# Resource ownership and entry point of the whole-network kernel: semaphores, PSUM banks, the DRAM spill tensor and the build function

A Trainium2 kernel in raw Bass, reviewed for correctness before it was run.

## The reference

~~~python
import jax, jax.numpy as jnp
from jax import lax
import numpy as np
D_MODEL = 1024
BATCH = 1
SEQ = 512
DEPTH = 2
HEAD_DIM = 64
N_Q_A = 16
N_KV_A = 2
GROUP_A = N_Q_A // N_KV_A
WINDOW = 128
BLOCK = 128
N_H_B = 16
ROT_DIM = HEAD_DIM // 4
ROPE_THETA = 500000.0
D_FF = -(-8 * D_MODEL // (3 * 256)) * 256
N_MIXERS = 2
N_A = (DEPTH + 1) // 2
N_B = DEPTH // 2
QKV_A = (N_Q_A + 2 * N_KV_A) * HEAD_DIM
QKV_B = 3 * N_H_B * HEAD_DIM
EPS = 1e-6
def rmsnorm(x, gain):
    xf = x.astype(jnp.float32)
    y = xf * lax.rsqrt(jnp.mean(xf * xf, axis=-1, keepdims=True) + EPS)
    return (y * gain.astype(jnp.float32)).astype(x.dtype)
def partial_rope(x, positions):
    half = ROT_DIM // 2
    inv_freq = jnp.power(jnp.float32(ROPE_THETA), -jnp.arange(half, dtype=jnp.float32) * 2.0 / ROT_DIM)
    ang = positions.astype(jnp.float32)[:, :, None, None] * inv_freq
    cos, sin = jnp.cos(ang), jnp.sin(ang)
    xr = x[..., :ROT_DIM].astype(jnp.float32)
    x1, x2 = xr[..., :half], xr[..., half:]
    rot = jnp.concatenate([x1 * cos - x2 * sin, x2 * cos + x1 * sin], axis=-1).astype(x.dtype)
    return jnp.concatenate([rot, x[..., ROT_DIM:]], axis=-1)
def sliding_window_sink_attention(h, positions, w_qkv, q_gain, k_gain, sinks, w_o):
    B, S, _ = h.shape
    qkv = h @ w_qkv
    q, k, v = jnp.split(qkv, [N_Q_A * HEAD_DIM, (N_Q_A + N_KV_A) * HEAD_DIM], axis=-1)
    q = q.reshape(B, S, N_Q_A, HEAD_DIM)
    k = k.reshape(B, S, N_KV_A, HEAD_DIM)
    v = v.reshape(B, S, N_KV_A, HEAD_DIM)
    q = partial_rope(rmsnorm(q, q_gain), positions)
    k = partial_rope(rmsnorm(k, k_gain), positions)
    q = q.reshape(B, S, N_KV_A, GROUP_A, HEAD_DIM)
    pad = jnp.zeros((B, BLOCK, N_KV_A, HEAD_DIM), k.dtype)
    kp = jnp.concatenate([pad, k], axis=1)
    vp = jnp.concatenate([pad, v], axis=1)
    scale = HEAD_DIM ** -0.5
    q_idx = jnp.arange(BLOCK)[:, None] + BLOCK
    k_idx = jnp.arange(2 * BLOCK)[None, :]
    rel = q_idx - k_idx
    band = (rel >= 0) & (rel < WINDOW)
    sink_logit = sinks.astype(jnp.float32).reshape(1, N_KV_A, GROUP_A, 1, 1)
    def block_fn(i):
        start = i * BLOCK
        qb = lax.dynamic_slice_in_dim(q, start, BLOCK, axis=1)
        kb = lax.dynamic_slice_in_dim(kp, start, 2 * BLOCK, axis=1)
        vb = lax.dynamic_slice_in_dim(vp, start, 2 * BLOCK, axis=1)
        s = jnp.einsum('bqkgd,bskd->bkgqs', qb, kb).astype(jnp.float32) * scale
        valid = band & (start - BLOCK + k_idx >= 0)
        s = jnp.where(valid, s, -jnp.inf)
        sink_col = jnp.broadcast_to(sink_logit, s.shape[:-1] + (1,))
        p = jax.nn.softmax(jnp.concatenate([s, sink_col], axis=-1), axis=-1)[..., :-1]
        o = jnp.einsum('bkgqs,bskd->bqkgd', p.astype(vb.dtype), vb)
        return o.reshape(B, BLOCK, N_Q_A * HEAD_DIM)
    out = lax.map(block_fn, jnp.arange(S // BLOCK))
    out = jnp.moveaxis(out, 0, 1).reshape(B, S, N_Q_A * HEAD_DIM)
    return out @ w_o
def stick_breaking_attention(h, w_qkv, w_o):
    B, S, _ = h.shape
    qkv = h @ w_qkv
    q, k, v = jnp.split(qkv, 3, axis=-1)
    q = q.reshape(B, S, N_H_B, HEAD_DIM)
    k = k.reshape(B, S, N_H_B, HEAD_DIM)
    v = v.reshape(B, S, N_H_B, HEAD_DIM)
    scale = HEAD_DIM ** -0.5
    k_idx = jnp.arange(S)[None, :]
    def block_fn(i):
        start = i * BLOCK
        qb = lax.dynamic_slice_in_dim(q, start, BLOCK, axis=1)
        z = jnp.einsum('bqhd,bshd->bhqs', qb, k).astype(jnp.float32) * scale
        t_idx = start + jnp.arange(BLOCK)[:, None]
        strict = k_idx < t_idx
        log_beta = jax.nn.log_sigmoid(z)
        log_one_minus = jnp.where(strict, jax.nn.log_sigmoid(-z), 0.0)
        rc = lax.cumsum(log_one_minus, axis=3, reverse=True)
        after = jnp.pad(rc[..., 1:], ((0, 0), (0, 0), (0, 0), (0, 1)))
        a = jnp.where(strict, jnp.exp(log_beta + after), 0.0)
        o = jnp.einsum('bhqs,bshd->bqhd', a.astype(v.dtype), v)
        return o.reshape(B, BLOCK, N_H_B * HEAD_DIM)
    out = lax.map(block_fn, jnp.arange(S // BLOCK))
    out = jnp.moveaxis(out, 0, 1).reshape(B, S, N_H_B * HEAD_DIM)
    return out @ w_o
def swiglu(h, w_gate, w_up, w_down):
    return (jax.nn.silu(h @ w_gate) * (h @ w_up)) @ w_down
def first_inputs(seed: int = 0) -> dict:
    key = jax.random.key(seed)
    ks = jax.random.split(key, 20)
    f32 = jnp.float32
    nrm = lambda k, shape, s: jax.random.normal(k, shape, f32) * s
    x = jax.random.normal(ks[0], (BATCH, SEQ, D_MODEL), f32)
    c = jax.random.normal(ks[1], (BATCH, D_MODEL), f32)
    offset = jax.random.randint(ks[2], (BATCH, 1), 0, 4096, dtype=jnp.int32)
    positions = offset + jnp.arange(SEQ, dtype=jnp.int32)[None, :]
    return {
        'x': x,
        'c': c,
        'positions': positions,
        'ada_w': nrm(ks[3], (DEPTH, D_MODEL, 6 * D_MODEL), 0.5 * D_MODEL ** -0.5),
        'ada_b': nrm(ks[4], (DEPTH, 6 * D_MODEL), 0.01),
        'norm1_g': 1.0 + nrm(ks[5], (DEPTH, D_MODEL), 0.05),
        'norm2_g': 1.0 + nrm(ks[6], (DEPTH, D_MODEL), 0.05),
        'wqkv_a': nrm(ks[7], (N_A, D_MODEL, QKV_A), D_MODEL ** -0.5),
        'q_norm_a': 1.0 + nrm(ks[8], (N_A, HEAD_DIM), 0.05),
        'k_norm_a': 1.0 + nrm(ks[9], (N_A, HEAD_DIM), 0.05),
        'sinks_a': nrm(ks[10], (N_A, N_Q_A), 1.0),
        'wo_a': nrm(ks[11], (N_A, N_Q_A * HEAD_DIM, D_MODEL), (N_Q_A * HEAD_DIM) ** -0.5),
        'wqkv_b': nrm(ks[12], (N_B, D_MODEL, QKV_B), D_MODEL ** -0.5),
        'wo_b': nrm(ks[13], (N_B, N_H_B * HEAD_DIM, D_MODEL), (N_H_B * HEAD_DIM) ** -0.5),
        'w_gate': nrm(ks[14], (DEPTH, D_MODEL, D_FF), D_MODEL ** -0.5),
        'w_up': nrm(ks[15], (DEPTH, D_MODEL, D_FF), D_MODEL ** -0.5),
        'w_down': nrm(ks[16], (DEPTH, D_FF, D_MODEL), D_FF ** -0.5),
    }
def first_block(x, c, positions, ada_w, ada_b, norm1_g, norm2_g, wqkv_a, q_norm_a, k_norm_a,
              sinks_a, wo_a, wqkv_b, wo_b, w_gate, w_up, w_down):
    cond = jax.nn.silu(c)
    for i in range(DEPTH):
        mod = (cond @ ada_w[i] + ada_b[i])[:, None, :]
        sh1, sc1, g1, sh2, sc2, g2 = jnp.split(mod, 6, axis=-1)
        h = rmsnorm(x, norm1_g[i]) * (1.0 + sc1) + sh1
        j = i // N_MIXERS
        if i % N_MIXERS == 0:
            y = sliding_window_sink_attention(h, positions, wqkv_a[j], q_norm_a[j], k_norm_a[j],
                                              sinks_a[j], wo_a[j])
        else:
            y = stick_breaking_attention(h, wqkv_b[j], wo_b[j])
        x = x + g1 * y
        h = rmsnorm(x, norm2_g[i]) * (1.0 + sc2) + sh2
        x = x + g2 * swiglu(h, w_gate[i], w_up[i], w_down[i])
    return x
DEPTH_2 = 1
D_CONV = D_MODEL
CONV_A_WIDTH = 3
EXPAND = 2
D_INNER = EXPAND * D_MODEL
N_HEADS = D_INNER // HEAD_DIM
N_GROUPS = 4
D_STATE = 128
SSD_CONV_WIDTH = 4
CHUNK = 128
D_XBC = D_INNER + 2 * N_GROUPS * D_STATE
D_FF_2 = 2816
FFN_CONV_WIDTH = 3
N_IN = 2 * D_MODEL + 3 * D_CONV + D_INNER + D_XBC + N_HEADS
EPS_2 = 1e-5
DT_MIN = 1e-3
DT_MAX = 1e-1
def rmsnorm_2(x, w):
    xf = x.astype(jnp.float32)
    y = xf * lax.rsqrt(jnp.mean(xf * xf, axis=-1, keepdims=True) + EPS_2)
    return (y * w.astype(jnp.float32)).astype(x.dtype)
def causal_dwconv(x, w):
    k, c = w.shape
    return lax.conv_general_dilated(
        x, w[:, None, :].astype(x.dtype), window_strides=(1,), padding=[(k - 1, 0)],
        dimension_numbers=("NWC", "WIO", "NWC"), feature_group_count=c)
def ssd_chunked_scan(xh, dt, a, bmat, cmat):
    b, s, h, p = xh.shape
    g, n = bmat.shape[-2:]
    j = h // g
    c = s // CHUNK
    x_ = (xh.astype(jnp.float32) * dt[..., None]).reshape(b, c, CHUNK, g, j, p)
    log_a = jnp.moveaxis((dt * a).reshape(b, c, CHUNK, g, j), 2, -1)
    bc = bmat.astype(jnp.float32).reshape(b, c, CHUNK, g, n)
    cc = cmat.astype(jnp.float32).reshape(b, c, CHUNK, g, n)
    a_cum = jnp.cumsum(log_a, axis=-1)
    causal = jnp.tril(jnp.ones((CHUNK, CHUNK), dtype=bool))
    seg = a_cum[..., :, None] - a_cum[..., None, :]
    decay_in = jnp.exp(jnp.where(causal, seg, -jnp.inf))
    cb = jnp.einsum("bclgn,bcsgn->bcgls", cc, bc)
    y_diag = jnp.einsum("bcgjls,bcsgjp->bclgjp", cb[:, :, :, None] * decay_in, x_)
    decay_to_end = jnp.exp(a_cum[..., -1:] - a_cum)
    states = jnp.einsum("bclgn,bcgjl,bclgjp->bcgjpn", bc, decay_to_end, x_)
    chunk_decay = jnp.exp(a_cum[..., -1])
    def step(carry, inp):
        st, dec = inp
        return carry * dec[..., None, None] + st, carry
    init = jnp.zeros((b, g, j, p, n), jnp.float32)
    _, prev = lax.scan(step, init, (jnp.moveaxis(states, 1, 0), jnp.moveaxis(chunk_decay, 1, 0)))
    prev = jnp.moveaxis(prev, 0, 1)
    y_off = jnp.einsum("bclgn,bcgjpn,bcgjl->bclgjp", cc, prev, jnp.exp(a_cum))
    return (y_diag + y_off).reshape(b, s, h, p)
def gated_group_rmsnorm(y, z, w):
    bsz, s, d = y.shape
    yf = (y.astype(jnp.float32) * jax.nn.silu(z.astype(jnp.float32))).reshape(bsz, s, N_GROUPS, d // N_GROUPS)
    yf = yf * lax.rsqrt(jnp.mean(yf * yf, axis=-1, keepdims=True) + EPS_2)
    return (yf.reshape(bsz, s, d) * w.astype(jnp.float32)).astype(y.dtype)
def hybrid_mixer(u, w_in, conv_a_w, w_a_out, ssd_conv_w, ssd_conv_b, dt_bias, a_log,
                 d_skip, ssd_norm_w, w_s_out, w_o):
    bsz, s, _ = u.shape
    proj = u @ w_in
    sizes = [D_MODEL, D_MODEL, D_CONV, D_CONV, D_CONV, D_INNER, D_XBC, N_HEADS]
    offsets = np.cumsum(sizes)[:-1].tolist()
    gate_a, gate_s, b_a, c_a, v_a, z, xbc, dt_raw = jnp.split(proj, offsets, axis=-1)
    y_a = (b_a * causal_dwconv(c_a * v_a, conv_a_w)) @ w_a_out
    xbc = jax.nn.silu(causal_dwconv(xbc, ssd_conv_w) + ssd_conv_b)
    xs, bs, cs = jnp.split(xbc, [D_INNER, D_INNER + N_GROUPS * D_STATE], axis=-1)
    xh = xs.reshape(bsz, s, N_HEADS, HEAD_DIM)
    dt = jax.nn.softplus(dt_raw.astype(jnp.float32) + dt_bias.astype(jnp.float32))
    a = -jnp.exp(a_log.astype(jnp.float32))
    y = ssd_chunked_scan(xh, dt, a,
                         bs.reshape(bsz, s, N_GROUPS, D_STATE),
                         cs.reshape(bsz, s, N_GROUPS, D_STATE))
    y = y + d_skip.astype(jnp.float32)[:, None] * xh.astype(jnp.float32)
    y = y.reshape(bsz, s, D_INNER).astype(u.dtype)
    y_s = gated_group_rmsnorm(y, z, ssd_norm_w) @ w_s_out
    merged = jax.nn.sigmoid(gate_a) * y_a + jax.nn.sigmoid(gate_s) * y_s
    return merged @ w_o
def conv_gated_mlp(v, w_up, ffn_conv_w, ffn_conv_b, w_down):
    hv = v @ w_up
    h1, h3 = jnp.split(hv, 2, axis=-1)
    h1 = causal_dwconv(h1, ffn_conv_w) + ffn_conv_b
    return (jax.nn.silu(h1) * h3) @ w_down
def second_inputs(seed: int = 0) -> dict:
    key = jax.random.key(seed)
    ks = jax.random.split(key, 24)
    f32 = jnp.float32
    def nrm(k, shape, scale):
        return jax.random.normal(k, shape, f32) * scale
    dt0 = jnp.exp(jax.random.uniform(ks[9], (DEPTH_2, N_HEADS), f32)
                  * (np.log(DT_MAX) - np.log(DT_MIN)) + np.log(DT_MIN))
    dt_bias = dt0 + jnp.log(-jnp.expm1(-dt0))
    return {
        "x": nrm(ks[0], (BATCH, SEQ, D_MODEL), 1.0),
        "norm_mix_w": 1.0 + nrm(ks[1], (DEPTH_2, D_MODEL), 0.02),
        "w_in": nrm(ks[2], (DEPTH_2, D_MODEL, N_IN), D_MODEL ** -0.5),
        "conv_a_w": nrm(ks[3], (DEPTH_2, CONV_A_WIDTH, D_CONV), CONV_A_WIDTH ** -0.5),
        "w_a_out": nrm(ks[4], (DEPTH_2, D_CONV, D_MODEL), D_CONV ** -0.5),
        "ssd_conv_w": nrm(ks[5], (DEPTH_2, SSD_CONV_WIDTH, D_XBC), SSD_CONV_WIDTH ** -0.5),
        "ssd_conv_b": nrm(ks[6], (DEPTH_2, D_XBC), 0.02),
        "dt_bias": dt_bias,
        "a_log": jnp.log(jax.random.uniform(ks[7], (DEPTH_2, N_HEADS), f32, 1.0, 16.0)),
        "d_skip": 1.0 + nrm(ks[8], (DEPTH_2, N_HEADS), 0.02),
        "ssd_norm_w": 1.0 + nrm(ks[10], (DEPTH_2, D_INNER), 0.02),
        "w_s_out": nrm(ks[11], (DEPTH_2, D_INNER, D_MODEL), D_INNER ** -0.5),
        "w_o": nrm(ks[12], (DEPTH_2, D_MODEL, D_MODEL), D_MODEL ** -0.5),
        "norm_ffn_w": 1.0 + nrm(ks[13], (DEPTH_2, D_MODEL), 0.02),
        "w_up": nrm(ks[14], (DEPTH_2, D_MODEL, 2 * D_FF_2), D_MODEL ** -0.5),
        "ffn_conv_w": nrm(ks[15], (DEPTH_2, FFN_CONV_WIDTH, D_FF_2), FFN_CONV_WIDTH ** -0.5),
        "ffn_conv_b": nrm(ks[16], (DEPTH_2, D_FF_2), 0.02),
        "w_down": nrm(ks[17], (DEPTH_2, D_FF_2, D_MODEL), D_FF_2 ** -0.5),
        "final_norm_w": 1.0 + nrm(ks[18], (D_MODEL,), 0.02),
    }
def second_block(x, norm_mix_w, w_in, conv_a_w, w_a_out, ssd_conv_w, ssd_conv_b, dt_bias,
              a_log, d_skip, ssd_norm_w, w_s_out, w_o, norm_ffn_w, w_up, ffn_conv_w,
              ffn_conv_b, w_down, final_norm_w):
    h = x
    for l in range(DEPTH_2):
        u = rmsnorm_2(h, norm_mix_w[l])
        h = h + hybrid_mixer(u, w_in[l], conv_a_w[l], w_a_out[l], ssd_conv_w[l], ssd_conv_b[l],
                             dt_bias[l], a_log[l], d_skip[l], ssd_norm_w[l], w_s_out[l], w_o[l])
        v = rmsnorm_2(h, norm_ffn_w[l])
        h = h + conv_gated_mlp(v, w_up[l], ffn_conv_w[l], ffn_conv_b[l], w_down[l])
    return rmsnorm_2(h, final_norm_w)
def setup_inputs(seed=0):
    out = dict(first_inputs(seed))
    for name, value in second_inputs(seed + 1).items():
        if name != "x":
            out[name + "_2"] = value
    return out
def reference(
    x, c, positions, ada_w, ada_b, norm1_g, norm2_g, wqkv_a, q_norm_a, k_norm_a, sinks_a, wo_a,
    wqkv_b, wo_b, w_gate, w_up, w_down, norm_mix_w_2, w_in_2, conv_a_w_2, w_a_out_2,
    ssd_conv_w_2, ssd_conv_b_2, dt_bias_2, a_log_2, d_skip_2, ssd_norm_w_2, w_s_out_2, w_o_2,
    norm_ffn_w_2, w_up_2, ffn_conv_w_2, ffn_conv_b_2, w_down_2, final_norm_w_2,
):
    x = first_block(
        x, c, positions, ada_w, ada_b, norm1_g, norm2_g, wqkv_a, q_norm_a, k_norm_a, sinks_a,
        wo_a, wqkv_b, wo_b, w_gate, w_up, w_down,
    )
    return second_block(
        x, norm_mix_w_2, w_in_2, conv_a_w_2, w_a_out_2, ssd_conv_w_2, ssd_conv_b_2, dt_bias_2,
        a_log_2, d_skip_2, ssd_norm_w_2, w_s_out_2, w_o_2, norm_ffn_w_2, w_up_2, ffn_conv_w_2,
        ffn_conv_b_2, w_down_2, final_norm_w_2,
    )
_drawn_inputs = setup_inputs
def setup_inputs(seed=0):
    import zlib
    import numpy as np
    out = dict(_drawn_inputs(seed))
    spreads = {}
    factors = {'ada_b': 2.677,
     'norm1_g': 3.039,
     'q_norm_a': 8.0,
     'k_norm_a': 8.0,
     'sinks_a': 6.577,
     'norm_mix_w_2': 2.67,
     'ssd_conv_b_2': 16.14,
     'd_skip_2': 200.0,
     'ssd_norm_w_2': 115.284,
     'norm_ffn_w_2': 19.622,
     'ffn_conv_b_2': 27.287,
     'final_norm_w_2': 21.705}
    for name, (base, spread) in spreads.items():
        noise = np.random.default_rng([zlib.crc32(name.encode()), seed]).standard_normal(out[name].shape)
        drawn = base * np.exp(spread * noise) if base else spread * noise
        out[name] = __import__('jax').numpy.asarray(drawn.astype(out[name].dtype))
    for name, factor in factors.items():
        out[name] = (out[name] * factor).astype(out[name].dtype)
    return out
~~~

## The kernel before

This version passed the check below.

Parts that the change does not touch are left out, as marked.

~~~python
from collections import deque
import numpy as np
import concourse.bass as bass
from concourse import mybir
F = mybir.dt.float32
R = mybir.dt.float32r
I32 = mybir.dt.int32
ACT = mybir.ActivationFunctionType
ALU = mybir.AluOpType
P = 128
S = 512
D = 1024
KD = D // P
DFF = 2816
KF = DFF // P
HALF = 12
UNITS = 361
NRAW = 3
NW = 3
NSLOT = 31
NADA = 8
NEG = -1.0e30
EPS1 = 1e-6
EPS2 = 1e-5
def spans(parts):
    out, at = {}, 0
    for name, n in parts:
        out[name] = (at, n)
        at += n
    return out, at
CONST, NCONST = spans([
    ("ident", 128), ("tri", 128), ("nones", 128), ("maskA", 256), ("capB", 128), ("maskB", 128),
    ("maskS", 128), ("perm", 128), ("heads", 2), ("one", 1), ("invf", 1), ("sgn", 1), ("half", 8),
])
VEC, NVEC = spans([
    ("c", 8), ("ada_b", 96), ("norm1", 16), ("norm2", 16), ("qg", 1), ("kg", 1), ("sinks", 16),
    ("mix", 8), ("ffn", 8), ("fin", 8), ("caw", 24), ("scw", 96), ("scb", 24), ("snw", 16),
    ("fcw", 66), ("fcb", 22), ("skip", 16), ("dtb", 1), ("alog", 1),
])
def constants():
    c = np.zeros((P, NCONST), np.float32)
    def put(name, a):
        at, n = CONST[name]
        c[:, at:at + n] = a
    i = np.arange(P)
    put("ident", np.eye(P))
    put("tri", np.where(i[:, None] >= i[None, :], -1.0, 0.0))
    put("nones", -1.0)
    j = np.arange(2 * P)
    put("maskA", np.where((j[None, :] > i[:, None]) & (j[None, :] <= i[:, None] + P), 0.0, NEG))
    put("capB", np.where(i[:, None] < i[None, :], 3.0e38, 0.0))
    put("maskB", np.where(i[:, None] < i[None, :], 1.0, 0.0))
    put("maskS", np.where(i[:, None] <= i[None, :], 1.0, 0.0))
    perm = np.zeros((P, P))
    inv = np.power(500000.0, -np.arange(8) * 2.0 / 16)
    invf, sgn = np.zeros(P), np.zeros(P)
    for b in (0, 64):
        for r in range(8):
            perm[b + 8 + r, b + r] = 1.0
            perm[b + r, b + 8 + r] = 1.0
            invf[b + r] = invf[b + 8 + r] = inv[r]
            sgn[b + r], sgn[b + 8 + r] = -1.0, 1.0
    put("perm", perm)
    put("heads", np.stack([i < 64, i >= 64], 1))
    put("one", 1.0)
    put("invf", invf[:, None])
    put("sgn", sgn[:, None])
    put("half", -0.5)
    return c
class Line:
    def __init__(self, sem):
        self.sem, self.n, self.todo, self.seen = sem, 0, [], {}
    def wait(self, *marks):
        for m in marks:
            if m is not None and self.seen.get(id(m[0]), 0) < m[1]:
                self.seen[id(m[0])] = m[1]
                self.todo.append(lambda e, m=m: e.wait_ge(m[0], m[1]))
    def do(self, f, *marks):
        self.wait(*marks)
        self.todo.append(f)
    def mark(self, f, *marks):
        self.wait(*marks)
        self.n += 1
        self.todo.append(lambda e: f(e).then_inc(self.sem, 1))
        return (self.sem, self.n)
    def play(self, e):
        for f in self.todo:
            f(e)
class Buf:
    def __init__(self, ap):
        self.ap, self.after = ap, ()
class Store:
    def __init__(self, bufs):
        self.free = deque(bufs)
        self.least = len(self.free)
    def take(self, line):
        b = self.free.popleft()
        self.least = min(self.least, len(self.free))
        line.wait(*b.after)
        return b
    def give(self, b, *after):
        assert b not in self.free
        b.after = after
        self.free.append(b)
    def pick(self, b):
        self.free.remove(b)
def weave(main, side, every):
    n, left = 0, True
    for _ in main:
        n += 1
        while left and n >= every:
            n -= every
            left = next(side, None) is not None
    for _ in side:
        pass
def run(gen):
    for _ in gen:
        pass
def program(nc, io, blocks, stop=None):
    sems = {n: nc.alloc_semaphore(n) for n in ("s_pe", "s_act", "s_dve", "s_pool", "s_in", "s_pos", "s_out")}
    s_raw = [nc.alloc_semaphore(f"s_raw{i}") for i in range(NRAW)]
    s_ada = [nc.alloc_semaphore(f"s_ada{i}") for i in range(3)]
    s_ya = [nc.alloc_semaphore(f"s_ya{i}") for i in range(KD)]
    s_x = [nc.alloc_semaphore(f"s_x{i}") for i in range(KD)]
    T, A, V, G, SP = (Line(sems.get(n)) for n in ("s_pe", "s_act", "s_dve", "s_pool", None))
    at = [-(-nc.sbuf_base // 64) * 64]
    def place(name, shape, dt=F, where=None):
        n = -(-4 * int(np.prod(shape[1:])) // 64) * 64
        h = nc.alloc_sbuf_tensor_at(name, shape, dt, offset=at[0] if where is None else where)
        if where is None:
            at[0] += n
        return h
    X = place("X", [P, KD, S])
    cst = place("cst", [P, NCONST])
    vec = place("vec", [P, NVEC])
    small = place("small", [P, 1400])
    raw = place("raw", [P, NRAW, 1024])
    whi = place("whi", [P, NW, 1024], R)
    wlo = place("wlo", [P, NW, 1024], R)
    hhi = place("hhi", [P, KD, S], R)
    hlo = place("hlo", [P, KD, S], R)
    ahi = place("ahi", [P, HALF, S], R)
    alo = place("alo", [P, HALF, S], R)
    triR = place("triR", [P, 256], R)
    slab_at = at[0]
    slab = place("slab", [P, NSLOT * S])
    pos = place("pos", [P, S], I32, where=slab_at + 16 * 4 * S)
    slots = [Buf(slab[:, i * S:(i + 1) * S]) for i in range(NSLOT)]
    tmp = Store(slots[:NSLOT - NADA])
    banks = Store([Buf(nc.alloc_psum_tensor(f"pb{i}", [P, S], F)[:, :]) for i in range(8)])
    def C(name, a=0, n=None):
        o, w = CONST[name]
        return cst[:, o + a:o + (w if n is None else a + n)]
    def W(name, a=0, n=1):
        o, _ = VEC[name]
        return vec[:, o + a:o + a + n]
    ident = C("ident")
    used = [0]
    def cols(n):
        a = used[0]
        used[0] += n
        assert used[0] <= 1400
        return small[:, a:a + n]
    def rev(ap, pat, **kw):
        return ap.rearrange(pat, **kw)
    SP.do(lambda e: e.dma_start(cst[:, :], io["consts"]).then_inc(sems["s_in"], 16))
    SP.do(lambda e: e.dma_start(vec[:, :], io["vecs"]).then_inc(sems["s_in"], 16))
    SP.do(lambda e: e.dma_start(pos[:, :], io["positions"][0].partition_broadcast(P)).then_inc(sems["s_pos"], 16))
    got_in, got_pos = (sems["s_in"], 32), (sems["s_pos"], 16)
    xmark = []
    for k in range(KD):
        SP.do(lambda e, k=k: e.dma_start(X[:, k, :], io["xT"][k * P:(k + 1) * P, :]).then_inc(s_x[k], 16))
        xmark.append((s_x[k], 16))
    class Stream:
        loaded = split = used = 0
        done = {}
        halves = {}
        freed = {}
        def load(self):
            u = self.loaded
            if u >= UNITS:
                return
            self.loaded += 1
            r = u % NRAW
            SP.do(lambda e: e.dma_start(raw[:, r, :], io["stream"][u]).then_inc(s_raw[r], 16), self.freed.get(u - NRAW))
        def cut(self):
            u = self.split
            if u >= UNITS:
                return
            self.split += 1
            r, w = u % NRAW, u % NW
            landed = (s_raw[r], 16 * (u // NRAW + 1))
            hi = A.mark(lambda e: e.activation(whi[:, w, :], raw[:, r, :], ACT.Copy), landed, self.done.get(u - NW))
            lo = V.mark(lambda e: e.tensor_tensor(wlo[:, w, :], raw[:, r, :], whi[:, w, :].bitcast(F), ALU.subtract),
                        hi, self.done.get(u - NW))
            self.halves[u] = (hi, lo)
            self.freed[u] = lo
            self.load()
        def block(self, spec):
            n = len(blocks)
            blocks.append(spec)
            u, b = divmod(n, 8)
            if b == 0:
                T.wait(*self.halves[u])
            return u, u % NW, b
        def consumed(self, u, mark):
            self.done[u] = mark
            self.cut()
    st = Stream()
    def prefetch():
        for _ in range(NRAW):
            st.load()
        for _ in range(NW):
            st.cut()
    def three(out, a, b, first, last):
        (ah, al), (bh, bl) = a, b
        T.do(lambda e: e.matmul(out, ah, bh, start=first, stop=False))
        T.do(lambda e: e.matmul(out, ah, bl, start=False, stop=False))
        return lambda e: e.matmul(out, al, bh, start=False, stop=last)
    def gemm(acts, K, outs, order="k", rows=P):
        M = len(outs)
        steps = [(k, m) for k in range(K) for m in range(M)] if order == "k" else [(k, m) for m in range(M) for k in range(K)]
        bank = {}
        for k, m in steps:
            name, col, evac = outs[m]
            if m not in bank:
                bank[m] = banks.take(T)
            u, w, b = st.block((name, k, col))
            hi, lo, marks = acts[k]
            T.wait(*marks)
# ... lines 231 to 238 left out
            else:
                T.do(f)
            yield 1
    def gemm_rows(acts, K, name, col, evac):
        bank = [banks.take(T) for _ in range(4)]
        for k in range(K):
            at4 = [st.block((name, k, col + P * j)) for j in range(4)]
            u, w, b = at4[0]
            hi, lo, marks = acts[k]
            T.wait(*marks)
            sl = slice(b * P, b * P + S)
            for t in range(4):
# ... lines 251 to 258 left out
                else:
                    T.do(f)
                yield 1
    def halve(src, hi, lo, *ready):
# ... lines 263 to 265 left out
    class Stats:
# ... lines 267 to 269 left out
        def add(self, src, ready):
# ... lines 271 to 273 left out
            return m
        def flush(self, keep=0, last=False):
            while len(self.wait) > keep:
                sq, m = self.wait.pop(0)
# ... lines 278 to 280 left out
                for c in range(4):
# ... lines 282 to 284 left out
                    if c < 3:
                        T.do(f, m)
                    else:
                        self.mark = T.mark(f)
# ... lines 289 to 297 left out
    def spread(r, ready, width=1):
        b = banks.take(T)
        n = P // width
        for i in range(4 * width):
# ... lines 302 to 304 left out
            if i < 4 * width - 1:
                T.do(f, ready)
            else:
                m = T.mark(f)
# ... lines 309 to 349 left out
    def ada_load(l, j, k):
        n = ada_n[0]
        ada_n[0] += 1
        i = n % 3
        SP.do(lambda e: e.dma_start(ada[i], io["ada_w"][l, k * P:(k + 1) * P, j * D:(j + 1) * D]).then_inc(s_ada[i], 16),
              ada_free.get(n - 3))
        return n, ada[i], (s_ada[i], 16 * (n // 3 + 1))
    def mod_finish(l, j, bank, mark):
        m = V.mark(lambda e: e.tensor_tensor(mod[l, j], bank.ap[:, 0:8], W("ada_b", 48 * l + 8 * j, 8), ALU.add), mark, got_in)
# ... lines 359 to 363 left out
    def mod_on_tensor(l, j):
        bank = banks.take(T)
        for k in range(KD):
            n, a, landed = ada_load(l, j, k)
            for d in range(8):
# ... lines 369 to 371 left out
                if d < 7:
                    T.do(f, landed, m_cond)
                else:
                    mark = T.mark(f)
            ada_free[n] = mark
        mod_finish(l, j, bank, mark)
    def mods_on_vector(which):
        acc_free = None
        for l, j in which:
# ... lines 381 to 390 left out
            for d in range(8):
                f = lambda e, d=d, bank=bank: e.matmul(bank.ap[:, d:d + 1], acc[:, d * P:(d + 1) * P], C("one"), start=(d == 0),
                                            stop=True, skip_group_check=True)
                if d < 7:
                    T.do(f, m)
                else:
                    acc_free = T.mark(f)
# ... lines 398 to 404 left out
    TWO_PI = 2.0 * np.pi
# ... lines 406 to 408 left out
    MAGIC = 12582912.0
# ... lines 410 to 425 left out
    LIM = 3.1415925
# ... lines 427 to 451 left out
    def dump_x():
        for k in range(KD):
            SP.do(lambda e, k=k: e.dma_start(io["outT"][k * P:(k + 1) * P, :], X[:, k, :]).then_inc(sems["s_out"], 16), xmark[k])
        SP.wait((sems["s_out"], 16 * KD))
    def rope(src, ready):
        b = banks.take(T)
# ... lines 458 to 466 left out
    def attention_a(acts):
# ... lines 468 to 484 left out
        def keys():
# ... lines 486 to 497 left out
            for c in range(4):
                f = lambda e, c=c: e.transpose(bv.ap[:, c * P:(c + 1) * P], v.ap[:, c * P:(c + 1) * P], ident)
                if c < 3:
                    T.do(f, mv)
                else:
                    mt = T.mark(f)
# ... lines 504 to 509 left out
        def query(t):
# ... lines 511 to 516 left out
            def scores(i):
                lo = P if i == 0 else 0
                b = [banks.take(T), banks.take(T)]
                for h in range(2):
# ... lines 521 to 523 left out
                    if h == 0:
                        T.do(f, mq, mk)
                    else:
                        ms = T.mark(f)
# ... lines 528 to 541 left out
            def exps(i):
                lo, sm, nm, m = box[i]
                den, es = cols(2), cols(2)
                for h in range(2):
                    sl = slice(256 * h + lo, 256 * h + 256)
                    A.do(lambda e, sl=sl, h=h: e.activation(
                        sm.ap[:, sl], sm.ap[:, sl], ACT.Exp, bias=nm[:, h:h + 1], scale=r[:, 2 * i + h:2 * i + h + 1],
                        accum_out=den[:, h:h + 1]), m, mr)
# ... lines 550 to 616 left out
        for b, mk in ((hold["kr"][0], T), (hold["vn"][0], T), (cosT, V), (sinT, V)):
            tmp.give(b, (mk.sem, mk.n))
        return out_marks
    def project(acts, K, name, l, jg, weave_with=None, first=0.0):
        s = Stats()
        gate = None if jg is None else (lambda d: mod[l, jg][:, d:d + 1])
        def both():
            gm = None if jg is None else modmark[l, jg]
            yield from gemm(acts, K, [(name, P * d, residual(d, gate, s, gm)) for d in range(4)])
            yield from gemm(acts, K, [(name, P * d, residual(d, gate, s, gm)) for d in range(4, 8)], "m")
        weave(both(), mods_some(weave_with), 4)
        return s
# ... lines 629 to 633 left out
    def ffn(acts, l):
# ... lines 635 to 638 left out
        for part, (f0, f1) in enumerate(((0, HALF), (HALF, KF))):
# ... lines 640 to 660 left out
            def grow():
                for f in range(f0, f1, 2):
                    ng, nu, o = names
                    yield from gemm(acts, KD, [(ng, P * f, gate_evac(f)), (ng, P * f + P, gate_evac(f + 1)),
                                               (nu, o + P * f, up_evac(f)), (nu, o + P * f + P, up_evac(f + 1))])
            weave(grow(), mods_some(200), 4)
# ... lines 667 to 670 left out
            def fall():
                for d0, order in ((0, "k"), (4, "m" if part else "k")):
                    yield from gemm(a, f1 - f0, [(name, P * d, residual(d, gate, sp, gm)) for d in range(d0, d0 + 4)], order)
            weave(fall(), mods_some(200), 4)
            seen[0] = (T.sem, T.n)
        return s
    def conv_silu(bank, mark, name, tiles, width, i, bias):
# ... lines 678 to 684 left out
    def stick(acts):
# ... lines 686 to 733 left out
        def sums(it, state):
# ... lines 735 to 738 left out
            for jj, nn, ml in heads[t, h] + [(j, n, hl)]:
                tri = triR[:, 0:P] if jj == j else triR[:, P:2 * P]
                ww = S - P * jj
                for part in stk:
                    m = T.mark(lambda e, tri=tri, part=part, nn=nn, ww=ww: e.matmul(
                        b.ap[:, w - ww:w], tri, part[:, nn, 0:ww], start=False, stop=True, skip_group_check=True), *ml, m_tri)
                if j == 0:
                    parts_free[nn] = m
# ... lines 747 to 797 left out
        def qk(*ts):
            outs = []
            for t in ts:
                outs += [("qkv_b", P * t, qk_evac(("q", t), 0.125)), ("qkv_b", D + P * t, qk_evac(("k", t), 1.0))]
            return gemm(acts, KD, outs)
        def vrows(half):
            return gemm_rows(acts, KD, "qkv_b", 2 * D + S * half, v_evac(half))
        run(vrows(0))
        run(qk(0))
        for t in range(1, 8):
            def main(t=t):
                if t == 4:
                    yield from vrows(1)
                yield from qk(t)
            weave(main(), side([t - 1]), 3 if t != 4 else 6)
        run(side([7]))
        run(drain())
        for b in slots[:12]:
            tmp.give(b, *parts_free.values())
        return [out_marks[t] for t in range(8)]
    def mixer(acts):
        held = {}
        def copied(key):
            def evac(bank, mark):
                t = tmp.take(A)
                m = A.mark(lambda e: e.activation(t.ap, bank.ap, ACT.Copy), mark)
                banks.give(bank, m)
                held[key] = (t, m)
            return evac
        ya_in = {}
        def v_evac(i):
            def evac(bank, mark):
                c, mc = held["c", i]
                m = V.mark(lambda e: e.tensor_tensor(c.ap, c.ap, bank.ap, ALU.mult), mc, mark)
                banks.give(bank, m)
                t = tmp.take(V)
                m = V.mark(lambda e: e.tensor_scalar(t.ap, c.ap, W("caw", 16 + i), None, ALU.mult), m)
                for d in (1, 2):
                    m = V.mark(lambda e, d=d: e.scalar_tensor_tensor(t.ap[:, d:], c.ap[:, :S - d], W("caw", 8 * (2 - d) + i),
                                                                     t.ap[:, d:], ALU.mult, ALU.add), m)
                tmp.give(c, m)
                held["cv", i] = (t, m)
            return evac
        def b_evac(i):
            def evac(bank, mark):
                t, mt = held["cv", i]
                m = V.mark(lambda e: e.tensor_tensor(t.ap, t.ap, bank.ap, ALU.mult), mt, mark)
                banks.give(bank, m)
                hl = halve(t.ap, *a_out[i], m)
                tmp.give(t, *hl)
                ya_in[i] = (*a_out[i], hl)
            return evac
        spilled = []
        def spill(i):
            def evac(bank, mark):
                t = tmp.take(A)
                m = A.mark(lambda e: e.activation(t.ap, bank.ap, ACT.Copy), mark)
                banks.give(bank, m)
                SP.do(lambda e: e.dma_start(io["ya"][i], t.ap).then_inc(s_ya[i], 16), m)
                spilled.append((s_ya[i], 16))
                tmp.give(t, (s_ya[i], 16))
            return evac
        for i in range(8):
            run(gemm(acts, KD, [("w_in", 3072 + P * i, copied(("c", i))), ("w_in", 4096 + P * i, v_evac(i)),
                                ("w_in", 2048 + P * i, b_evac(i))]))
        dtb = {}
        def dt_evac(bank, mark):
            v, u, ac = (tmp.take(V) for _ in range(3))
            n = slice(0, 32)
            neg = cols(1)
            m = V.mark(lambda e: e.tensor_scalar(v.ap[n, :], bank.ap[n, :], W("dtb")[n, :], None, ALU.add), mark)
            banks.give(bank, m)
            A.wait(*u.after)
            mu = A.mark(lambda e: e.activation(u.ap[n, :], v.ap[n, :], ACT.Abs), m)
            mu = A.mark(lambda e: e.activation(u.ap[n, :], u.ap[n, :], ACT.Exp, scale=-1.0), mu)
            ma = A.mark(lambda e: e.activation(neg[n, :], W("alog")[n, :], ACT.Exp))
            mu = A.mark(lambda e: e.activation(u.ap[n, :], u.ap[n, :], ACT.Ln, bias=1.0), mu)
            m = V.mark(lambda e: e.scalar_tensor_tensor(v.ap[n, :], v.ap[n, :], 0.0, u.ap[n, :], ALU.max, ALU.add), mu, m)
            mu = V.mark(lambda e: e.tensor_scalar(u.ap[n, :], v.ap[n, :], neg[n, :], -1.0, ALU.mult, ALU.mult), m, ma)
            for c in range(4):
                cs = slice(c * P, c * P + P)
                mc = V.mark(lambda e, cs=cs: e.tensor_tensor_scan(ac.ap[n, cs], ones32[n, cs], u.ap[n, cs], 0.0, ALU.mult, ALU.add),
                            mu, m_ones)
            b = banks.take(T)
            for c in range(4):
                cs = slice(c * P, c * P + P)
                T.do(lambda e, c=c, cs=cs: e.transpose(b.ap[:, 32 * c:32 * c + 32], v.ap[n, cs], ident[n, n]), m)
                T.do(lambda e, c=c, cs=cs: e.transpose(b.ap[:, P + 32 * c:P + 32 * c + 32], ac.ap[n, cs], ident[n, n]), mc)
                mt = T.mark(lambda e, c=c: e.matmul(b.ap[:, 256 + 32 * c:288 + 32 * c],
                                                    ac.ap[n, c * P + P - 1:c * P + P].to_broadcast([32, P]), ident[n, n],
                                                    start=True, stop=True))
            nat = tmp.take(A)
            m = A.mark(lambda e: e.activation(nat.ap[:, 0:384], b.ap[:, 0:384], ACT.Copy), mt)
            banks.give(b, m)
            tmp.give(v, mt)
            tmp.give(u, mc)
            dec = tmp.take(V)
            md = V.mark(lambda e: e.tensor_tensor(dec.ap[:, 0:P], nat.ap[:, 256:384], nat.ap[:, P:256], ALU.subtract), m)
            md = A.mark(lambda e: e.activation(dec.ap[:, 0:P], dec.ap[:, 0:P], ACT.Exp), md)
            me = A.mark(lambda e: e.activation(dec.ap[:, P:256], nat.ap[:, 256:384], ACT.Exp))
            dtb.update(ac=ac, mac=mc, nat=nat, mnat=m, dec=dec, mdec=(md, me), ends=[ac, nat, dec])
        ones = tmp.take(V)
        ones32 = ones.ap
        m_ones = V.mark(lambda e: e.memset(ones32, 1.0))
        run(gemm(acts, KD, [("dt", 0, dt_evac)], rows=32))
        tmp.give(ones, (V.sem, V.n))
        def ya_main():
            a = [ya_in[i] for i in range(8)]
            for d in (0, 4):
                yield from gemm(a, KD, [("w_a_out", P * (d + i), spill(d + i)) for i in range(4)])
        run(ya_main())
        ya_read = (T.sem, T.n)
        def xbc(i):
            def evac(bank, mark):
                held["x", i] = conv_silu(bank, mark, "scw", 24, 4, i, W("scb", i))
            return evac
        def xgroup(g):
            yield from gemm(acts, KD, [("w_in", 7168 + P * i, xbc(i)) for i in range(4 * g, 4 * g + 4)])
            yield from gemm(acts, KD, [("w_in", 7168 + P * i, xbc(i)) for i in (16 + g, 20 + g)])
        def per_head(ap, c, g):
            o = 32 * c + 8 * g
# ... lines 919 to 921 left out
        def four(f, ready):
            b = banks.take(T)
            for c in range(4):
                if c < 3:
                    T.do(lambda e, c=c: f(e, b.ap[:, c * P:(c + 1) * P], c), *ready)
                else:
                    m = T.mark(lambda e, c=c: f(e, b.ap[:, c * P:(c + 1) * P], c), *ready)
            return b, m
        def ssd(g):
# ... lines 931 to 977 left out
            def decays(h):
                H = 8 * g + h
# ... lines 980 to 994 left out
            def outputs(h, d):
# ... lines 996 to 1001 left out
                for c in range(4):
# ... lines 1003 to 1005 left out
                    if c:
                        q, mq = states[c - 1]
                        m = T.mark(lambda e, q=q, cs=cs: e.matmul(y.ap[p, cs], q.ap[:, hs], ex.ap[:, cs], start=False, stop=True), me, mq)
                tmp.give(sg, m)
                tmp.give(ex, m)
                if h % 2:
                    x, mx = xs[j]
                    mo = V.mark(lambda e: e.scalar_tensor_tensor(x.ap, x.ap, W("skip", 4 * g + j), y.ap, ALU.mult, ALU.add), m, mx)
                    banks.give(y, mo)
                    held["y", 4 * g + j] = (x, mo)
                return m
            d = decays(0)
            yield 1
            for h in range(1, 8):
                nd = decays(h)
                yield 1
                outputs(h - 1, d)
                d = nd
                yield 1
            m = outputs(7, d)
            for x, _ in xd + states:
                tmp.give(x, m)
            tmp.give(cb, d[1])
            tmp.give(Ct, d[3])
        gstats, gacts = {}, {}
        def z_evac(i):
            def evac(bank, mark):
                y, my = held["y", i]
                t = tmp.take(A)
                m = A.mark(lambda e: e.activation(t.ap, bank.ap, ACT.Silu), mark)
                banks.give(bank, m)
                m = V.mark(lambda e: e.tensor_tensor(y.ap, y.ap, t.ap, ALU.mult), m, my)
                tmp.give(t, m)
                held["y", i] = (y, m)
                g = i // 4
                if i % 4 == 0:
                    gstats[g] = Stats()
                gstats[g].flush(keep=1)
                gstats[g].add(y.ap, m)
            return evac
        def zgroup(g):
            yield from gemm(acts, KD, [("w_in", 5120 + P * i, z_evac(i)) for i in range(4 * g, 4 * g + 4)])
        def gated(g, out, free=()):
            src = [held["y", i] for i in range(4 * g, 4 * g + 4)]
            ys = normed(gstats[g].rsqrt(1.0 / 512, EPS2), [(y.ap, m) for y, m in src], lambda j: W("snw", 4 * g + j), None, out, free)
            for (y, _), (_, _, hl) in zip(src, ys):
                tmp.give(y, *hl)
            gacts[g] = ys
        run(xgroup(0))
        def seg(g):
            if g >= 2:
                yield from zgroup(g - 2)
                gated(g - 2, a_out[4 * (g - 2):4 * (g - 2) + 4], (ya_read,))
            if g < 4:
                yield from xgroup(g)
        for g in range(1, 5):
            weave(seg(g), ssd(g - 1), 1.4 if g == 1 else 2.6)
        run(zgroup(3))
        for b in dtb["ends"]:
            tmp.give(b, (T.sem, T.n), (V.sem, V.n))
        ya = []
        def fetch(i):
            t = tmp.take(SP)
            SP.do(lambda e: e.dma_start(t.ap, io["ya"][i]).then_inc(s_ya[i], 16), spilled[i])
            ya.append((t, (s_ya[i], 32)))
        for i in range(8):
            fetch(i)
        mix = {}
        def gate_a(i):
            def evac(bank, mark):
                t = tmp.take(A)
                m = A.mark(lambda e: e.activation(t.ap, bank.ap, ACT.Sigmoid), mark)
                banks.give(bank, m)
                y, my = ya[i]
                mix["a", i] = (y, V.mark(lambda e: e.tensor_tensor(y.ap, y.ap, t.ap, ALU.mult), m, my))
                tmp.give(t, mix["a", i][1])
            return evac
        def gate_s(i):
            def evac(bank, mark):
                t = tmp.take(A)
                m = A.mark(lambda e: e.activation(t.ap, bank.ap, ACT.Sigmoid), mark)
                banks.give(bank, m)
                mix["s", i] = (t, m)
            return evac
        for fn, col in ((gate_a, 0), (gate_s, D)):
            for d in (0, 4):
                run(gemm(acts, KD, [("w_in", col + P * (d + i), fn(d + i)) for i in range(4)]))
        gated(3, h_out[0:4], ((T.sem, T.n),))
        merged = []
        def merge(i):
            def evac(bank, mark):
                t, mt = mix["s", i]
                y, my = mix["a", i]
                m = V.mark(lambda e: e.tensor_tensor(t.ap, t.ap, bank.ap, ALU.mult), mark, mt)
                banks.give(bank, m)
                m = V.mark(lambda e: e.tensor_tensor(t.ap, t.ap, y.ap, ALU.add), m, my)
                out = h_out[4 + i] if i < 4 else a_out[i - 4]
                hl = halve(t.ap, *out, m, mark)
                tmp.give(t, *hl)
                tmp.give(y, m)
                merged.append((*out, hl))
            return evac
        a = [x for g in range(4) for x in gacts[g]]
        for d in (0, 4):
            run(gemm(a, 16, [("w_s_out", P * (d + i), merge(d + i)) for i in range(4)]))
        return merged
    stick_hi = place("stick_hi", [P, 6, S], R, where=slab_at)
    stick_lo = place("stick_lo", [P, 6, S], R, where=slab_at + 6 * 4 * S)
    acts = mod_norm(stats, 0, 1, 0)
    if stop == "norm":
        for k in range(KD):
            hi, lo, mk = acts[k]
            xmark[k] = V.mark(lambda e, k=k, hi=hi, lo=lo: e.tensor_tensor(X[:, k, :], hi.bitcast(F), lo.bitcast(F), ALU.add), *mk)
        dump_x()
        return T, A, V, G, SP
    run(mods_some(9))
    o = attention_a(acts)
    s = project(o, KD, "wo_a", 0, 2, 12)
    if stop == "attn_a":
        dump_x()
        return T, A, V, G, SP
    run(mods_some(9))
    s = ffn(mod_norm(s, 0, 4, 3), 0)
    run(mods)
    if stop == "l0":
        dump_x()
        return T, A, V, G, SP
    o = stick(mod_norm(s, 1, 1, 0))
    s = project(o, KD, "wo_b", 1, 2)
    if stop == "attn_b":
        dump_x()
        return T, A, V, G, SP
    s = ffn(mod_norm(s, 1, 4, 3), 1)
    merged = mixer(normed(s.rsqrt(1.0 / D, EPS2), x_src(), lambda k: W("mix", k), None, h_out))
    s = project(merged, KD, "w_o", 2, None)
    if stop == "mix":
        dump_x()
        return T, A, V, G, SP
    s = ffn(normed(s.rsqrt(1.0 / D, EPS2), x_src(), lambda k: W("ffn", k), None, h_out), 2)
    b, mb = spread(*s.rsqrt(1.0 / D, EPS2))
    def final(k):
        m = V.mark(lambda e: e.scalar_tensor_tensor(X[:, k, :], X[:, k, :], W("fin", k), b.ap, ALU.mult, ALU.mult), mb, xmark[k])
        SP.do(lambda e: e.dma_start(io["outT"][k * P:(k + 1) * P, :], X[:, k, :]).then_inc(sems["s_out"], 16), m)
    for k in range(KD):
        final(k)
    SP.wait((sems["s_out"], 16 * KD))
    assert len(blocks) == 8 * UNITS
    return T, A, V, G, SP
def kernel_body(nc, io, blocks, stop=None):
    lines = program(nc, io, blocks, stop)
    with nc.Block() as block:
        block.tensor(lines[0].play)
        block.scalar(lines[1].play)
        block.vector(lines[2].play)
        block.gpsimd(lines[3].play)
        block.sync(lines[4].play)
def layout(inputs, blocks):
    f = {n: np.asarray(a) for n, a in inputs.items()}
    heads = np.array([h * 64 + r for t in range(8) for h in (t, t + 8) for r in range(64)])
    qkv = f["wqkv_a"][0]
    w_in = f["w_in_2"][0]
    mats = {
        "qkv_a": np.concatenate([qkv[:, heads], qkv[:, D:]], 1), "wo_a": f["wo_a"][0][heads],
        "qkv_b": f["wqkv_b"][0], "wo_b": f["wo_b"][0], "w_in": w_in,
        "dt": np.concatenate([w_in[:, 10240:], np.zeros((D, 96), np.float32)], 1),
        "w_a_out": f["w_a_out_2"][0], "w_s_out": f["w_s_out_2"][0], "w_o": f["w_o_2"][0], "up": f["w_up_2"][0],
    }
    for l in range(2):
        mats[f"gate{l}"], mats[f"up{l}"] = f["w_gate"][l], f["w_up"][l]
        mats[f"down{l}0"], mats[f"down{l}1"] = f["w_down"][l][:HALF * P], f["w_down"][l][HALF * P:]
    mats["down20"], mats["down21"] = f["w_down_2"][0][:HALF * P], f["w_down_2"][0][HALF * P:]
    stream = np.zeros((UNITS, P, 1024), np.float32)
    for n, (name, k, c) in enumerate(blocks):
        stream[n // 8, :, (n % 8) * P:(n % 8 + 1) * P] = mats[name][k * P:(k + 1) * P, c:c + P]
    vec = np.zeros((P, NVEC), np.float32)
    def put(name, a):
        o, n = VEC[name]
        vec[:, o:o + n] = a
    def tiles(a):
        return a.reshape(-1, P).T
    put("c", tiles(f["c"]))
    put("ada_b", tiles(f["ada_b"]))
    put("norm1", tiles(f["norm1_g"]))
    put("norm2", tiles(f["norm2_g"]))
    put("qg", np.concatenate([f["q_norm_a"][0]] * 2)[:, None])
    put("kg", np.concatenate([f["k_norm_a"][0]] * 2)[:, None])
    order = np.array([h for t in range(8) for h in (t, t + 8)])
    put("sinks", np.broadcast_to(f["sinks_a"][0][order], (P, 16)))
    put("mix", tiles(f["norm_mix_w_2"]))
    put("ffn", tiles(f["norm_ffn_w_2"]))
    put("fin", tiles(f["final_norm_w_2"]))
    put("caw", tiles(f["conv_a_w_2"]))
    put("scw", tiles(f["ssd_conv_w_2"]))
    put("scb", tiles(f["ssd_conv_b_2"]))
    put("snw", tiles(f["ssd_norm_w_2"]))
    put("fcw", tiles(f["ffn_conv_w_2"]))
    put("fcb", tiles(f["ffn_conv_b_2"]))
    put("skip", tiles(np.repeat(f["d_skip_2"][0], 64)))
    for name in ("dtb", "alog"):
        o, _ = VEC[name]
        vec[:32, o] = f["dt_bias_2" if name == "dtb" else "a_log_2"][0]
    return {
        "xT": np.ascontiguousarray(f["x"][0].T), "positions": f["positions"], "ada_w": f["ada_w"],
        "consts": constants(), "vecs": vec, "stream": stream,
    }
SHAPES = {
    "xT": ((D, S), F), "positions": ((1, S), I32), "ada_w": ((2, D, 6 * D), F), "consts": ((P, NCONST), F),
    "vecs": ((P, NVEC), F), "stream": ((UNITS, P, 1024), F),
}
def build(stop=None):
    import concourse.bacc as bacc
    nc = bacc.Bacc("TRN2", target_bir_lowering=False, num_devices=1)
    io = {n: nc.dram_tensor(n, shape, dt, kind="ExternalInput").ap() for n, (shape, dt) in SHAPES.items()}
    io["ya"] = nc.dram_tensor("ya", (KD, P, S), F, kind="Internal").ap()
    io["outT"] = nc.dram_tensor("outT", (D, S), F, kind="ExternalOutput").ap()
    blocks = []
    kernel_body(nc, io, blocks, stop)
    return nc, blocks
def kernel(**inputs):
    from concourse.bass_utils import run_bass_kernel_spmd
    nc, blocks = build()
    r = run_bass_kernel_spmd(nc, [layout(inputs, blocks)], core_ids=[0])
    return np.ascontiguousarray(r.results[0]["outT"].T)[None]
~~~

## The change

The kernel's instruction lines stay as they are, while its resources gain scoped lifetimes. Semaphores and the eight PSUM banks are opened through an `ExitStack` that also holds the `Block`, so everything is released together once the engines' programs have been emitted. The internal DRAM tensor for the spilled `y_a` tiles is declared inside `program`, where it is used. The separate `build` helper is folded into `kernel`.

~~~diff
--- before.py
+++ after.py
@@ -1,5 +1,6 @@
 from collections import deque
+from contextlib import ExitStack
 import numpy as np
 import concourse.bass as bass
 from concourse import mybir
 F = mybir.dt.float32
@@ -115,14 +116,17 @@
         pass
 def run(gen):
     for _ in gen:
         pass
-def program(nc, io, blocks, stop=None):
-    sems = {n: nc.alloc_semaphore(n) for n in ("s_pe", "s_act", "s_dve", "s_pool", "s_in", "s_pos", "s_out")}
-    s_raw = [nc.alloc_semaphore(f"s_raw{i}") for i in range(NRAW)]
-    s_ada = [nc.alloc_semaphore(f"s_ada{i}") for i in range(3)]
-    s_ya = [nc.alloc_semaphore(f"s_ya{i}") for i in range(KD)]
-    s_x = [nc.alloc_semaphore(f"s_x{i}") for i in range(KD)]
+def program(nc, ctx, io, blocks, stop=None):
+    def sem(name):
+        return ctx.enter_context(nc.semaphore(name))
+    sems = {n: sem(n) for n in ("s_pe", "s_act", "s_dve", "s_pool", "s_in", "s_pos", "s_out")}
+    s_raw = [sem(f"s_raw{i}") for i in range(NRAW)]
+    s_ada = [sem(f"s_ada{i}") for i in range(3)]
+    s_ya = [sem(f"s_ya{i}") for i in range(KD)]
+    s_x = [sem(f"s_x{i}") for i in range(KD)]
+    ya_dram = nc.dram_tensor("ya", (KD, P, S), F, kind="Internal").ap()
     T, A, V, G, SP = (Line(sems.get(n)) for n in ("s_pe", "s_act", "s_dve", "s_pool", None))
     at = [-(-nc.sbuf_base // 64) * 64]
     def place(name, shape, dt=F, where=None):
         n = -(-4 * int(np.prod(shape[1:])) // 64) * 64
@@ -146,9 +150,9 @@
     slab = place("slab", [P, NSLOT * S])
     pos = place("pos", [P, S], I32, where=slab_at + 16 * 4 * S)
     slots = [Buf(slab[:, i * S:(i + 1) * S]) for i in range(NSLOT)]
     tmp = Store(slots[:NSLOT - NADA])
-    banks = Store([Buf(nc.alloc_psum_tensor(f"pb{i}", [P, S], F)[:, :]) for i in range(8)])
+    banks = Store([Buf(ctx.enter_context(nc.psum_tensor(f"pb{i}", [P, S], F))[:, :]) for i in range(8)])
     def C(name, a=0, n=None):
         o, w = CONST[name]
         return cst[:, o + a:o + (w if n is None else a + n)]
     def W(name, a=0, n=1):
@@ -852,9 +856,9 @@
             def evac(bank, mark):
                 t = tmp.take(A)
                 m = A.mark(lambda e: e.activation(t.ap, bank.ap, ACT.Copy), mark)
                 banks.give(bank, m)
-                SP.do(lambda e: e.dma_start(io["ya"][i], t.ap).then_inc(s_ya[i], 16), m)
+                SP.do(lambda e: e.dma_start(ya_dram[i], t.ap).then_inc(s_ya[i], 16), m)
                 spilled.append((s_ya[i], 16))
                 tmp.give(t, (s_ya[i], 16))
             return evac
         for i in range(8):
@@ -1065,9 +1069,9 @@
             tmp.give(b, (T.sem, T.n), (V.sem, V.n))
         ya = []
         def fetch(i):
             t = tmp.take(SP)
-            SP.do(lambda e: e.dma_start(t.ap, io["ya"][i]).then_inc(s_ya[i], 16), spilled[i])
+            SP.do(lambda e: e.dma_start(t.ap, ya_dram[i]).then_inc(s_ya[i], 16), spilled[i])
             ya.append((t, (s_ya[i], 32)))
         for i in range(8):
             fetch(i)
         mix = {}
@@ -1151,10 +1155,11 @@
     SP.wait((sems["s_out"], 16 * KD))
     assert len(blocks) == 8 * UNITS
     return T, A, V, G, SP
 def kernel_body(nc, io, blocks, stop=None):
-    lines = program(nc, io, blocks, stop)
-    with nc.Block() as block:
+    with ExitStack() as ctx:
+        lines = program(nc, ctx, io, blocks, stop)
+        block = ctx.enter_context(nc.Block())
         block.tensor(lines[0].play)
         block.scalar(lines[1].play)
         block.vector(lines[2].play)
         block.gpsimd(lines[3].play)
@@ -1211,18 +1216,14 @@
 SHAPES = {
     "xT": ((D, S), F), "positions": ((1, S), I32), "ada_w": ((2, D, 6 * D), F), "consts": ((P, NCONST), F),
     "vecs": ((P, NVEC), F), "stream": ((UNITS, P, 1024), F),
 }
-def build(stop=None):
-    import concourse.bacc as bacc
-    nc = bacc.Bacc("TRN2", target_bir_lowering=False, num_devices=1)
+def kernel(**inputs):
+    import concourse.bacc as _bacc
+    from concourse.bass_utils import run_bass_kernel_spmd as _run
+    nc = _bacc.Bacc("TRN2", target_bir_lowering=False, num_devices=1)
     io = {n: nc.dram_tensor(n, shape, dt, kind="ExternalInput").ap() for n, (shape, dt) in SHAPES.items()}
-    io["ya"] = nc.dram_tensor("ya", (KD, P, S), F, kind="Internal").ap()
     io["outT"] = nc.dram_tensor("outT", (D, S), F, kind="ExternalOutput").ap()
     blocks = []
-    kernel_body(nc, io, blocks, stop)
-    return nc, blocks
-def kernel(**inputs):
-    from concourse.bass_utils import run_bass_kernel_spmd
-    nc, blocks = build()
-    r = run_bass_kernel_spmd(nc, [layout(inputs, blocks)], core_ids=[0])
+    kernel_body(nc, io, blocks)
+    r = _run(nc, [layout(inputs, blocks)], core_ids=[0])
     return np.ascontiguousarray(r.results[0]["outT"].T)[None]
~~~

## The check

The check is the build for the chip, then a run in the instruction-level simulator with its race detector on. The run must end, and the outputs must be finite and agree with the reference within bounds. The ways it can end:

A. it passes
B. a data race: two accesses to the same memory (SBUF, PSUM or DRAM) that nothing orders, a PSUM bank conflict among them
C. a semaphore race: a wait that different increments can meet, or an increment or clear that is not ordered with a wait and can change what the wait sees
D. deadlock or hang: instructions wait on each other for ever, whether the build finds the cycle, the simulator stops, or the run times out
E. NaN or inf turns up in an output or on the way
F. wrong values: finite, but they differ from the reference by more than the check allows
G. a read of memory that was never written or still holds another tile's data, or an access out of bounds
H. the build refuses the kernel: no space, an operand or instruction that the hardware rules do not allow, or a check of the builder such as low-precision accumulation
I. the chip stops the program with an error

## The review, before the run

**Lifetime of the scoped resources.** This is the first thing the change could break. `program` only collects lambdas in `Line.todo`; the instructions are emitted by `play`, through `block.tensor(lines[0].play)` and its siblings. Releasing a bank or semaphore before emission would leave handles to freed resources.

The stack is opened in `kernel_body` before `program` runs, and `block = ctx.enter_context(nc.Block())` is entered last. `ExitStack` unwinds in reverse order, so the block closes first, then the eight banks, then the semaphores. That holds even if the block defers emission to its exit. Safe.

**Work outstanding at release.** A semaphore cleared with a DMA in flight would be a race.
- `s_out` ends at 16·8 = 128, and SP waits for `16 * KD`.
- `s_in` (32) and `s_pos` (16) feed the early marks.
- `s_x[k]` is waited on as `xmark[k]`.
- `s_raw` counts 121, 120 and 120 loads. Each load has a `cut` that waits on `16 * (u // NRAW + 1)`.
- `s_ada` is waited on by the consumer of each load.
- `s_ya[i]` goes to 16 on the spill and 32 on the fetch. SP waits on `spilled[i]` at 16 before the fetch. The multiply in `gate_a` waits on 32.

No DMA is left unobserved, and the final SP wait covers the output.

**Semaphore identity.** `Line.wait` keys `seen` on `id(m[0])`. `sems`, the `Line` objects and the `s_*` lists keep every handle alive throughout `program`, so no id is recycled. `enter_context` returns the yielded handle, one per name. There are 7 + 3 + 3 + 8 + 8 = 29 handles, well under the Trainium skill's 256 per core ("Trainium Kernel Development and Optimization").

**PSUM.** Each bank is `[P, S]` float32, which is 2048 bytes per partition. Eight fill the 16 KiB exactly. All eight are open together, so none can alias another. `Store` still hands them out with the same `after` marks, and no matmul start flag changed.

**SBUF.** Placement still uses `alloc_sbuf_tensor_at` from `nc.sbuf_base`. Adding up the `place` calls without an explicit `where` gives 211,776 bytes per partition, against about 208 KiB (212,992) usable. It is tight, but the sum is the same as before. Nothing moved into SBUF, so the base should not shift.

**DRAM spill tensor.** `ya_dram` has the old shape `(KD, P, S)`, dtype and kind. Both uses were converted: `dma_start(ya_dram[i], t.ap)` in `spill` and `dma_start(t.ap, ya_dram[i])` in `fetch`. The `io["ya"]` key is gone and no visible use of it remains. Slice `i` is written once and read once, ordered by the SP wait at 16. The Trainium skill's "DMA: Bandwidth & Descriptors" says queue order alone would not suffice; here the semaphore orders the pair.

**Closures and names.** The local `def sem(name)` precedes its uses in the comprehensions. Later `.sem` references are attributes of `Line`. `i` is a parameter of `spill(i)` and `fetch(i)`, so the deferred lambdas bind correctly.

**Entry point.** `kernel` builds the same `Bacc`, passes the same `SHAPES`, and calls `layout(inputs, blocks)` after `kernel_body` has filled `blocks`. `stop` defaults to `None`, so the full path and `assert len(blocks) == 8 * UNITS` still run. The output transpose is unchanged.

**Numerics and uninitialised reads.** No engine instruction, operand or wait value changes; only the DRAM handle in two DMAs is different. The previous version passed with this same arithmetic.

**Least trusted place.** `ctx.enter_context(nc.psum_tensor(f"pb{i}", [P, S], F))` passes the name first, as `alloc_psum_tensor` did. If the scoped form accepted only shape and dtype, the build would stop at once. `nc.semaphore(name)` with a positional name carries a smaller doubt of the same kind. A second, smaller doubt is whether closing a semaphore scope emits a clear; it would come after the block's end, and every count has been consumed by then.

Chances: A 0.87, B 0.02, C 0.02, D 0.01, E 0.005, F 0.015, G 0.01, H 0.045, I 0.005.

Forecast: A

## The result

The version passed the check.

## Why

The change replaces ownership of handles and leaves the recorded instructions alone, apart from the DRAM handle in two DMAs. The version before passed the same check, so the replaced lines and what depends on them were what needed checking.

**Emission inside the scopes.** In the printed lines `program` emits no engine instruction itself: it queues them in `Line.todo`, and they appear when `play` runs. `with ExitStack() as ctx:` encloses `lines = program(nc, ctx, io, blocks, stop)`, the entry into `nc.Block()` and the five engine calls. The block is entered last, so it closes first, before any bank or semaphore is released. Closing the stack around `program` alone would have let the deferred lambdas that name a bank or a semaphore use a released handle.

**All eight banks open together.** The list comprehension enters eight `psum_tensor` scopes in one stack, and none is left before the end. Each tile is 512 float32 values, or 2048 bytes per partition, so eight fill the 16 KiB. A `with` around each bank would have released one before the next was opened, and `Store` could then have handed out overlapping memory under eight names. The marks passed through `banks.give` would not have ordered those accesses.

**Semaphore identity and counts.** `Line.wait` remembers progress under `id(m[0])`. The handles stay referenced by `sems`, the `Line` objects and the `s_*` lists, so an id cannot pass to another object while waits are being recorded. A fresh handle at each use would have split that record or let ids be reused. Increments and wait values are as before: `s_ya[i]` still reaches 16 at the spill and 32 at the fetch, and `s_out` still reaches 128 against `16 * KD`.

**The spill tensor.** `ya_dram` keeps the shape, dtype and kind of the old `io["ya"]`, and both DMAs were converted. The fetch still waits on `spilled[i]`. Converting only one DMA would have raised a missing key when the block was played, because `io["ya"]` is no longer created.

**The entry point.** `blocks` is filled by `kernel_body` before `layout(inputs, blocks)` reads it. In the opposite order `stream` would have stayed all zeros and the outputs would have been wrong.

The pass also settles the open interface question: `nc.semaphore(name)` and `nc.psum_tensor(name, shape, dtype)` are accepted with a positional name.

Some things stay open. Nothing printed shows whether the scoped banks have the same addresses as the allocated ones, or whether leaving a semaphore scope emits a clear. The slips described above were not run. The left-out lines are vouched for only by the two passes.

## On a chip

By the Trainium skill's page "PSUM — Partial Sum Buffer", two engines reaching one bank and quadrant at the same time raise an error on silicon, reads against reads included; a simulator pass is no measurement of that timing. Nothing shown says what values the semaphores hold at a second launch now that they are scoped.

## The review in hindsight

The forecast was right. The deciding step was the first one: it noted that `program` only queues lambdas, then checked that the stack is opened before `program` and that the `Block` is entered last and so closes first. That answered the main danger of scoped resources from the code's own order. It then confirmed that all eight banks are open at once and that both uses of the spill tensor were converted.

Its largest remaining doubt, the argument order of `nc.psum_tensor`, could not be closed from the text, because the printed version before passes a name only to `alloc_psum_tensor`, not to the scoped form. Weighting it as a small chance of a build refusal was sound.

At least one statement went further than the printed lines. "`s_ada` is waited on by the consumer of each load" is visible only for `mod_on_tensor`; the wait in `mods_on_vector` lies in left-out lines. The conclusion did not depend on it, because those lines are unchanged and had passed before.

## What to carry to other kernels

When a kernel records instructions and emits them later, check that every scoped semaphore, bank and tensor outlives the emission, and not merely the function that recorded it. Check too that resources meant to coexist are all open at once, and that the completion of every DMA, not just the last one issued, is waited on before the scopes close. When a buffer is renamed or moved, count all its uses and confirm that its shape, dtype and ordering semaphore came along.
